# A change to a kernel

A Trainium2 kernel in Tile. Each change is traced through the code before it is run; then its result is given, and at the end why.

## The inputs

From the reference program:

~~~python
D_MODEL = 1024
BATCH = 1
SEQ = 1024
DEPTH = 1
GRID_W = 64
NA_WIDTH = D_MODEL // 2
NA_HEADS = 8
NA_HEAD_DIM = NA_WIDTH // NA_HEADS
WIN_ROWS_MAX = 8
WIN_COLS = 16
POOL_WIDTH = D_MODEL - NA_WIDTH
POOL_WINDOWS = (2, 4, 8, 16)
POOL_GROUPS = len(POOL_WINDOWS)
POOL_GROUP_DIM = POOL_WIDTH // POOL_GROUPS
MIX_WIDTH = NA_WIDTH + POOL_WIDTH
IN_WIDTH = 3 * NA_WIDTH + POOL_WIDTH
D_FF = -(-8 * D_MODEL // (3 * 256)) * 256
EPS = 1e-6
kernel_name = "hybrid_neighbourhood_attn_multiscale_pool_block"
_drawn_inputs = setup_inputs
def setup_inputs(seed: int = 0) -> dict:
    key = jax.random.key(seed)
    ks = jax.random.split(key, 14)
    f32 = jnp.float32
    nrm = lambda k, shape, fan_in: jax.random.normal(k, shape, f32) * fan_in ** -0.5
    gain = lambda k, shape: 1.0 + 0.02 * jax.random.normal(k, shape, f32)
    return {
        "x": jax.random.normal(ks[0], (BATCH, SEQ, D_MODEL), f32),
        "norm1_g": gain(ks[1], (DEPTH, D_MODEL)),
        "w_in": nrm(ks[2], (DEPTH, D_MODEL, IN_WIDTH), D_MODEL),
        "q_norm_g": gain(ks[3], (DEPTH, NA_HEAD_DIM)),
        "k_norm_g": gain(ks[4], (DEPTH, NA_HEAD_DIM)),
        "rpb": 0.1 * jax.random.normal(ks[5], (DEPTH, NA_HEADS, 2 * WIN_ROWS_MAX - 1, 2 * WIN_COLS - 1), f32),
        "w_pool": nrm(ks[6], (DEPTH, POOL_GROUPS, POOL_GROUP_DIM, POOL_GROUP_DIM), POOL_GROUP_DIM),
        "pool_scale": gain(ks[7], (DEPTH, POOL_WIDTH)),
        "w_out": nrm(ks[8], (DEPTH, MIX_WIDTH, D_MODEL), MIX_WIDTH),
        "norm2_g": gain(ks[9], (DEPTH, D_MODEL)),
        "w_gate": nrm(ks[10], (DEPTH, D_MODEL, D_FF), D_MODEL),
        "w_up": nrm(ks[11], (DEPTH, D_MODEL, D_FF), D_MODEL),
        "w_down": nrm(ks[12], (DEPTH, D_FF, D_MODEL), D_FF),
    }
def setup_inputs(seed=0):
    import zlib
    import numpy as np
    out = dict(_drawn_inputs(seed))
    spreads = {}
    factors = {'norm1_g': 4.401,
     'q_norm_g': 8.0,
     'k_norm_g': 8.0,
     'rpb': 17.868,
     'pool_scale': 4.978,
     'norm2_g': 12.57}
    for name, (base, spread) in spreads.items():
        noise = np.random.default_rng([zlib.crc32(name.encode()), seed]).standard_normal(out[name].shape)
        drawn = base * np.exp(spread * noise) if base else spread * noise
        out[name] = __import__('jax').numpy.asarray(drawn.astype(out[name].dtype))
    for name, factor in factors.items():
        out[name] = (out[name] * factor).astype(out[name].dtype)
    return out
~~~

## The kernel

This version passes the check below. Parts that the changes do not touch are left out, as marked.

~~~python
from contextlib import ExitStack
import concourse.bass as bass
import concourse.tile as tile
from concourse import mybir
from concourse._compat import with_exitstack
from concourse.masks import make_identity
F32 = mybir.dt.float32
F32R = mybir.dt.float32r
AF = mybir.ActivationFunctionType
ALU = mybir.AluOpType
AX = mybir.AxisListType
PSUM = bass.MemoryType.PSUM
P = 128
DM = 1024
T = 1024
KC = DM // P
NT = T // P
NPAIR = 4
HD = 64
DFF = 2816
NFC = DFF // P
EPS = 1e-6
NEG = -1.0e30
BIG = 3.0e38
CG0 = [0, 1, 3, 4]
COLPAT = [0, 1, 1, 2]
QR = [[0, 1], [0, 1, 2], [1, 2, 3], [2, 3]]
# ... lines 28 to 37 stand in the diff
    cp = ctx.enter_context(tc.tile_pool(name="cp", bufs=1))
    sp = ctx.enter_context(tc.tile_pool(name="sp", bufs=SLOTS))
    tq = ctx.enter_context(tc.tile_pool(name="tq", bufs=3))
    mmp = ctx.enter_context(tc.tile_pool(name="mmp", bufs=3, space=PSUM))
    ssp = ctx.enter_context(tc.tile_pool(name="ssp", bufs=2, space=PSUM))
    ptp = ctx.enter_context(tc.tile_pool(name="ptp", bufs=2, space=PSUM))
    pop = ctx.enter_context(tc.tile_pool(name="pop", bufs=1, space=PSUM))
    def slot(dt, name, shape=None):
        return sp.tile(shape or [P, 1024], dt, tag="t4", name=name)
    def touch(a):
        nc.gpsimd.memset(a.bitcast(F32)[:, 0:1], 0.0)
    def bank(pool, name):
        return pool.tile([P, 512], F32, tag="b", name=name)
    sm_sb = cp.tile([P, 14], F32, name="sm_sb")
    nc.scalar.dma_start(out=sm_sb, in_=sm)
    g1_sb, psc_sb, gqk = sm_sb[:, 0:8], sm_sb[:, 8:12], sm_sb[:, 12:14]
# ... lines 54 to 70 stand in the diff
        nc.scalar.activation(y, a, AF.Exp, scale=-0.5)
        nc.vector.tensor_tensor(out=a, in0=y, in1=y, op=ALU.mult)
        nc.vector.scalar_tensor_tensor(out=a, in0=a, scalar=-0.5, in1=v, op0=ALU.mult, op1=ALU.mult)
        nc.vector.scalar_tensor_tensor(out=y, in0=a, scalar=1.5, in1=y, op0=ALU.add, op1=ALU.mult)
    def split(h, l, src):
        nc.scalar.copy(h, src)
        nc.vector.tensor_tensor(out=l, in0=src, in1=h.bitcast(F32), op=ALU.subtract)
    raws = {}
    def fetch(key, src, shape, mk=None):
        name = "raw_" + "_".join(str(i) for i in key)
        raws[key] = mk(name) if mk else slot(F32, name, shape)
        nc.sync.dma_start(out=raws[key], in_=src)
# ... lines 83 to 91 stand in the diff
        fetch(("w1", p, kk), w1[p, :, 2 * kk : 2 * kk + 2, :], [P, 2, 384])
    def cook_w1(p, kk):
        hs = slot(F32R, f"w1h_{p}_{kk}", [P, 2, 384])
        ls = slot(F32R, f"w1l_{p}_{kk}", [P, 2, 384])
        cook(("w1", p, kk), hs, ls)
        for i in range(2):
            wp_h[p, 2 * kk + i] = hs[:, i, :]
            wp_l[p, 2 * kk + i] = ls[:, i, :]
    acc = None
    def cook_x(k):
        nonlocal acc
        raw = raws.pop(("x", k))
        h = slot(F32R, f"xh_{k}")
        l = slot(F32R, f"xl_{k}")
        nc.scalar.activation(h, raw, AF.Copy, scale=g1_sb[:, k : k + 1])
        sq = slot(F32, f"xsq_{k}")
        nc.scalar.activation(sq, raw, AF.Square)
        nc.vector.scalar_tensor_tensor(
            out=l, in0=raw, scalar=g1_sb[:, k : k + 1], in1=h.bitcast(F32), op0=ALU.mult, op1=ALU.subtract
        )
        if k:
            nc.gpsimd.tensor_tensor(out=acc, in0=acc, in1=sq, op=ALU.add)
        else:
            acc = sq
# ... lines 116 to 142 stand in the diff
        (kh, kl), qf, (vnh, vnl) = kT[p], qT[p], vn[p]
        v8 = tq.tile([P, 8], F32, name=f"v8_{p}_{tt}", tag="v8")
        y8 = tq.tile([P, 8], F32, name=f"y8_{p}_{tt}", tag="y8")
        for i, ps in enumerate(pss):
            t = 2 * tt + i
            sq = tq.tile([P, 256], F32, name=f"sq_{p}_{t}", tag="sq", bufs=1)
            nc.scalar.activation(sq, ps[:, :256], AF.Square)
            s4 = tq.tile([P, 4], F32, name=f"s4_{p}_{t}", tag="s4")
            nc.vector.tensor_reduce(
                out=s4, in_=sq.rearrange("p (h d) -> p h d", d=HD), axis=AX.X, op=ALU.add
            )
            nc.vector.tensor_scalar(
                out=v8[:, 4 * i : 4 * i + 4],
                in0=s4,
                scalar1=1.0 / HD,
                scalar2=evx[:, t : t + 1],
                op0=ALU.mult,
                op1=ALU.add,
            )
        rsqrt(tq, y8, v8, 8, f"q{p}_{tt}")
        qk = []
        for i, ps in enumerate(pss):
            t = 2 * tt + i
            qn = tq.tile([P, 256], F32, name=f"qn_{p}_{t}", tag="qn", bufs=4)
            nc.vector.tensor_tensor(
                out=qn.rearrange("p (h d) -> p h d", d=HD),
                in0=ps[:, :256].rearrange("p (h d) -> p h d", d=HD),
                in1=y8[:, 4 * i : 4 * i + 4].unsqueeze(2).to_broadcast([P, 4, HD]),
                op=ALU.mult,
            )
            nc.scalar.activation(vnh[:, t, :], ps[:, 256:384], AF.Copy, scale=rstd[:, t : t + 1])
            nc.vector.scalar_tensor_tensor(
                out=vnl[:, t, :],
                in0=ps[:, 256:384],
                scalar=rstd[:, t : t + 1],
                in1=vnh[:, t, :].bitcast(F32),
                op0=ALU.mult,
                op1=ALU.subtract,
# ... lines 181 to 199 stand in the diff
            nc.sync.dma_start(out=s4[0:96, 0], in_=n4[32:128, :, 0, :])
            nc.sync.dma_start(out=s4[96:128, 0], in_=n4[0:32, :, 1, :])
            nc.sync.dma_start(out=s4[0:32, 1], in_=n4[96:128, :, 0, :])
            nc.sync.dma_start(out=s4[32:128, 1], in_=n4[0:96, :, 1, :])
    mixf = {}
    wps = []
    def u_pool(up):
        ones = up.tile([P, P], F32, name="ones", bufs=1)
        nc.gpsimd.memset(ones, 1.0)
        edge = up.tile([P, 4, 16], F32, name="edge", bufs=1)
        for g, w in enumerate(POOL_W):
            h = w // 2
            for t in range(h):
# ... lines 213 to 228 stand in the diff
            wh, wl = wus[g]
            u = up.tile([P, T + 32], F32, name=f"u_{g}", tag="u")
            us[g] = u
            nc.gpsimd.memset(u[:, 0:16], 0.0)
            nc.gpsimd.memset(u[:, T + 16 : T + 32], 0.0)
            uv = u[:, 16 : 16 + T].rearrange("p (r k c e) -> p r c k e", r=4, k=4, c=8)
            rv = rb.rearrange("p (r c k e) -> p r c k e", r=4, c=8, k=4)
            for half in range(2):
                ps = bank(mmp, f"pu_{g}_{half}")
                hs = slice(half * 512, half * 512 + 512)
                for k in range(KC):
                    mm3(ps, wh[:, k], wl[:, k], xh[k][:, hs], xl[k][:, hs], k == 0, k == KC - 1)
                pv = ps.rearrange("p (r c k e) -> p r c k e", r=2, c=8, k=4)
                for i in range(2):
                    R = 2 * half + i
                    nc.vector.tensor_tensor(out=uv[:, R], in0=pv[:, i], in1=rv[:, R], op=ALU.mult)
        def u_win(g):
            u = us[g]
            w = POOL_W[g]
            hw = w // 2
            cur = u
            step = 1
            while step < w:
                nx = up.tile([P, T + 32], F32, name=f"pw_{g}_{step}", tag="pw")
                m = step // 2
                lo, hi = (1, T + 32) if step == 1 else (step, T + 32 - step)
                if step == 1:
                    a, c = cur[:, 0 : T + 31], cur[:, 1 : T + 32]
                else:
                    a, c = cur[:, lo - m : hi - m], cur[:, lo + m : hi + m]
                nc.vector.tensor_tensor(out=nx[:, lo:hi], in0=a, in1=c, op=ALU.add)
                cur = nx
                step *= 2
            o = 16
            nc.vector.tensor_tensor(
                out=cur[:, o : o + hw], in0=cur[:, o : o + hw], in1=edge[:, g, 0:hw], op=ALU.mult
            )
            if hw > 1:
                e0 = o + T - hw + 1
                nc.vector.tensor_tensor(
# ... lines 269 to 271 left out
                    op=ALU.mult,
                )
            d = slot(F32, f"d_{g}")
            dh = slot(F32R, f"dh_{g}")
            dl = slot(F32R, f"dl_{g}")
            nc.vector.scalar_tensor_tensor(
                out=d, in0=cur[:, o : o + T], scalar=1.0 / w, in1=u[:, o : o + T], op0=ALU.mult, op1=ALU.subtract
            )
            split(dh, dl, d)
            y = slot(F32, f"y_{g}")
            yv = y.rearrange("p (r c k e) -> p r k c e", r=4, c=8, k=4)
            wph, wpl = wps[0][:, g], wps[1][:, g]
            for half in range(2):
                ps = bank((ssp, pop)[half], f"py_{g}_{half}")
                hs = slice(half * 512, half * 512 + 512)
                mm3(ps, wph, wpl, dh[:, hs], dl[:, hs], True, True)
                pv = ps.rearrange("p (r k c e) -> p r k c e", r=2, k=4, c=8)
                for i in range(2):
                    nc.scalar.activation(
                        yv[:, 2 * half + i], pv[:, i], AF.Copy, scale=psc_sb[:, g : g + 1]
                    )
            mixf[4 + g] = y
        for g in range(4):
            if g < 2:
                fetch_wu(g + 2)
            fetch_w1(1, g)
            if g < 3:
                cook_wu(g + 1)
            u_mm(g)
            if g:
# ... lines 302 to 314 stand in the diff
        fetch_w1(0, i)
# ... lines 316 to 329 stand in the diff
    proj_alloc(0)
    cook_wu(0)
# ... lines 332 to 498 stand in the diff
    def cook_wo(c2, nh):
        ts_ = [slot(F32R, f"wo_{c2}_{nh}_{nm}", [P, 2, 512]) for nm in range(2)]
        cook(("wo", c2, nh), *ts_)
# ... lines 502 to 539 stand in the diff
        ts_ = slice(t % 4 * P, t % 4 * P + P)
        hf = t // 4
        for i, c in enumerate(cs):
            mm3(
                ps,
                mix[c, hf, 0][:, ts_],
                mix[c, hf, 1][:, ts_],
                wo[c, nh, 0],
                wo[c, nh, 1],
# ... lines 549 to 564 stand in the diff
    nc.sync.dma_start(out=g2b, in_=g2.to_broadcast([P, DM]))
# ... lines 566 to 572 stand in the diff
        nonlocal nbk
        hf = tt // 2
        v = tq.tile([P, 2], F32, name=f"v2_{tt}", tag="v2")
        y = tq.tile([P, 2], F32, name=f"y2_{tt}", tag="y2")
        h2s = []
        for i in range(2):
            t = 2 * tt + i
            h2 = slot(F32, f"h2_{t}")
            ss = tq.tile([P, 1], F32, name=f"s2_{t}", tag="s2")
            nc.scalar.activation(h2, x2[t], AF.Square, accum_out=ss)
            nc.vector.tensor_scalar(
                out=v[:, i : i + 1], in0=ss, scalar1=1.0 / DM, scalar2=EPS, op0=ALU.mult, op1=ALU.add
            )
            h2s.append(h2)
        rsqrt(tq, y, v, 2, f"h{tt}")
        for i in range(2):
            nc.vector.scalar_tensor_tensor(
                out=h2s[i], in0=x2[2 * tt + i], scalar=y[:, i : i + 1], in1=g2b, op0=ALU.mult, op1=ALU.mult
            )
        ts_ = slice(tt % 2 * 256, tt % 2 * 256 + 256)
        for kk in range(4):
            pt = bank(banks2[nbk % 3], f"ht_{tt}_{kk}")
            nbk += 1
# ... lines 596 to 602 stand in the diff
                hT[hf, kk, 0][:, :, ts_], hT[hf, kk, 1][:, :, ts_], pt.rearrange("p (s n) -> p s n", s=2)
            )
    wgu = {}
    ffn_loads = []
    for fc in range(NFC + 2):
        if fc < NFC:
            ffn_loads += [("g", fc), ("u", fc)]
        if fc >= 2:
            ffn_loads.append(("d", fc - 2))
    nfetch = ncook = 0
    def cook_ffn(n):
        nonlocal nfetch, ncook
        for _ in range(n):
            while nfetch < min(ncook + 3, len(ffn_loads)):
                nm, fc = ffn_loads[nfetch]
                src = {"g": wg, "u": wup, "d": wd}[nm][fc]
                fetch((nm, fc), src, [P, DM] if nm == "d" else [P, KC, P])
                nfetch += 1
            nm, fc = ffn_loads[ncook]
            shape = [P, DM] if nm == "d" else [P, KC, P]
            wgu[fc, nm] = (slot(F32R, f"w{nm}h_{fc}", shape), slot(F32R, f"w{nm}l_{fc}", shape))
            cook((nm, fc), *wgu[fc, nm])
            ncook += 1
# ... lines 626 to 635 stand in the diff
    norm2(2)
    norm2(3)
    ring = (mmp, ssp, mmp, ssp, mmp)
    ring8 = (mmp, ssp, ptp, mmp, pop, ssp, mmp, ptp)
    nrk = 0
    def fbank(name):
        nonlocal nrk
        r = ring if nrk < 8 else ring8
        nrk += 1
        return bank(r[nrk % len(r)], name)
    gt = {}
    def gate_up(fc, half):
        hs = slice(half * 512, half * 512 + 512)
        pss = []
        for nm in "gu":
            ps = fbank(f"p{nm}_{fc}_{half}")
            h, l = wgu[fc, nm]
            for k in range(KC):
                mm3(
                    ps,
                    h[:, k],
                    l[:, k],
                    hT[half, k // 2, 0][:, k % 2],
                    hT[half, k // 2, 1][:, k % 2],
                    k == 0,
                    k == KC - 1,
                )
            pss.append(ps)
        sg = tp2.tile([P, 512], F32, name=f"sg_{fc}_{half}", tag="sg")
        nc.scalar.activation(sg, pss[0], AF.Silu)
        nc.vector.tensor_tensor(out=sg, in0=pss[1], in1=sg, op=ALU.mult)
        split(gt[fc][0][:, hs], gt[fc][1][:, hs], sg)
    fc0 = 0
    for gi, gn in enumerate(GROUPS):
        fcs = range(fc0, fc0 + gn)
        for fc in fcs:
            gt[fc] = (slot(F32R, f"gh_{fc}"), slot(F32R, f"gl_{fc}"))
        if gi == 0:
            todo = [(0, 0), (1, 0), (0, 1), (1, 1), (2, 0), (2, 1), (3, 0), (3, 1)]
        else:
            todo = [(fc, half) for fc in fcs for half in range(2)]
        for fc, half in todo:
            if half == 0:
                cook_ffn(3 if fc < NFC - 2 else 1)
            gate_up(fc, half)
        for t in range(NT):
            ts_ = slice(t * P, t * P + P)
            for nh in range(2):
                ns = slice(nh * 512, nh * 512 + 512)
                ps = fbank(f"pd_{gi}_{t}_{nh}")
                for i, fc in enumerate(fcs):
                    mm3(
                        ps,
# ... lines 689 to 695 left out
                nc.vector.tensor_tensor(out=x2[t][:, ns], in0=ps, in1=x2[t][:, ns], op=ALU.add)
                if gi == len(GROUPS) - 1:
                    nc.sync.dma_start(out=out[t][:, ns], in_=x2[t][:, ns])
        fc0 += gn
def _tau(a):
    return a.reshape(4, 4, 8, 8, -1).transpose(0, 2, 1, 3, 4).reshape(T, -1)
def _bias_layout(np, rpb):
# ... lines 703 to 706 left out
    out = np.empty((NPAIR, 3, P, BW), rpb.dtype)
    for b, pat in ((0, 0), (1, 1), (3, 2)):
        for Q in (0, 1, 3):
            rs = QR[Q]
            n = np.arange(len(rs) * P)
            key_row = (rs[0] + n // P) * 4 + n // 8 % 4
            key_col = (CG0[b] + n // 32 % 4) * 8 + n % 8
            row, col = 4 * Q + rq, 16 * b + 8 * cg + c8
            r0, c0 = np.clip(row - 4, 0, 8)[:, None], np.clip(col - 8, 0, 48)[:, None]
            ok = (key_row >= r0) & (key_row < r0 + 8) & (key_col >= c0) & (key_col < c0 + 16)
            ri = np.where(ok, key_row - row[:, None] + 7, 15)
            ci = np.where(ok, key_col - col[:, None] + 15, 31)
            for pr in range(NPAIR):
                out[pr, pat, :, BCOL[Q] : BCOL[Q] + n.size] = pad[(2 * pr + j)[:, None], ri, ci]
    return out
def kernel(
    x, norm1_g, w_in, q_norm_g, k_norm_g, rpb, w_pool, pool_scale, w_out, norm2_g, w_gate, w_up, w_down
):
    import numpy as np
    import concourse.bacc as bacc
    from concourse.bass_utils import run_bass_kernel_spmd
    c = np.ascontiguousarray
    xt = c(_tau(np.asarray(x)[0]))
    w = np.asarray(w_in)[0].reshape(KC, P, 4, 4, P)
    w1 = w[:, :, :3].transpose(3, 1, 0, 2, 4).reshape(NPAIR, P, KC, 384)
    wu = w[:, :, 3].transpose(2, 1, 0, 3)
    col = lambda a: np.asarray(a)[0].reshape(KC, P, NFC, P).transpose(2, 1, 0, 3)
    small = [np.asarray(norm1_g)[0].reshape(KC, P), np.asarray(pool_scale)[0].reshape(4, P)]
    small += [np.tile(np.asarray(g)[0], 2)[None] for g in (q_norm_g, k_norm_g)]
    arrays = {
        "xT": c(xt.T).reshape(KC, P, T),
        "xt": xt.reshape(NT, P, DM),
        "w1": c(w1),
        "wu": c(wu),
        "rpbx": _bias_layout(np, np.asarray(rpb)[0]),
        "wpool": c(np.asarray(w_pool)[0].transpose(1, 0, 2)),
        "wout": c(np.asarray(w_out)[0].reshape(4, 2, P, 2, 512).transpose(0, 3, 2, 1, 4)),
        "wg": c(col(w_gate)),
        "wup": c(col(w_up)),
        "wd": c(np.asarray(w_down)[0]).reshape(NFC, P, DM),
        "g2": c(np.asarray(norm2_g)),
        "sm": c(np.concatenate([g.T for g in small], axis=1)),
# ... lines 749 to 754 left out
    out = nc.dram_tensor("out_x", (NT, P, DM), F32, kind="ExternalOutput").ap()
# ... lines 756 to 763 left out
~~~

## The check

Each version is built for the chip and then run in the instruction-level simulator with its race detector on. The run must end, and the outputs must be finite and agree with the reference within bounds. A version can fail by a data race, a semaphore race, a deadlock, NaN or inf, wrong values, a read of memory that it has not written, or a refusal by the build. The simulator fills memory that was never written with NaN and refuses most reads of bytes that still belong to an earlier tile. Tile gives a tile its slot at its first write; tiles of one tag take their slots in the order in which the code first writes them, while other ready work may be reordered; a deadlock over slots is found when the kernel is built.

## Change 1, to the kernel above

~~~diff
--- before.py
+++ after.py
@@ -28,10 +28,10 @@
 RQ = [[0, 1], [0, 1, 2], [1, 2, 3], [2, 3]]
 BCOL = [0, 256, 256, 640]
 BW = 896
-PBASE = [0, 2, 4, 6]
+LAG = 2
 POOL_W = [2, 4, 8, 16]
 GROUPS = [4, 4, 4, 4, 3, 3]
-SLOTS = 43
+SLOTS = 45
 @with_exitstack
 def hybrid_block(ctx, tc, xT, xt, w1, wu, rpbx, wpool, wout, wg, wup, wd, g2, sm, out):
     nc = tc.nc
@@ -54,17 +54,18 @@
     qscale = cp.tile([P, 1], F32, name="qscale")
     ident = cp.tile([P, P], F32, name="ident")
     make_identity(nc, ident)
-    qbd = []
-    for i in range(2):
-        pair = []
-        for s in "hl":
-            q_ = cp.tile([P, 4, 2, 64], F32R, name=f"qbd{s}{i}")
-            nc.gpsimd.memset(q_.bitcast(F32), 0.0)
-            pair.append(q_)
-        qbd.append(pair)
     vx = cp.tile([P, NT], F32, name="vx")
     evx = cp.tile([P, NT], F32, name="evx")
     rstd = cp.tile([P, NT], F32, name="rstd")
+    pin = False
+    def mm(*a, **k):
+        i = nc.tensor.matmul(*a, **k)
+        if pin:
+            tc.keep_in_program_order(i)
+    def tr(*a):
+        i = nc.tensor.transpose(*a)
+        if pin:
+            tc.keep_in_program_order(i)
     def rsqrt(pool, y, v, n, nm):
         a = pool.tile([P, n], F32, name=f"rsq_{nm}", tag=f"rsq{n}")
         nc.scalar.activation(a, v, AF.Ln)
@@ -83,9 +84,9 @@
     def cook(key, h, l):
         split(h, l, raws.pop(key))
     def mm3(ps, lh, ll, rh, rl, start, stop):
-        nc.tensor.matmul(ps, lh, rh, start=start, stop=False)
-        nc.tensor.matmul(ps, lh, rl, start=False, stop=False)
-        nc.tensor.matmul(ps, ll, rh, start=False, stop=stop)
+        mm(ps, lh, rh, start=start, stop=False)
+        mm(ps, lh, rl, start=False, stop=False)
+        mm(ps, ll, rh, start=False, stop=stop)
     xh, xl = [], []
     wp_h, wp_l = {}, {}
     def fetch_w1(p, kk):
@@ -116,27 +117,24 @@
         xh.append(h)
         xl.append(l)
     kT, qT, vn, vs = {}, {}, {}, {}
-    def proj_mm(p, t, ps, ks):
-        for k in ks:
-            mm3(
-                ps[:, :384],
-                xh[k][:, t * P : t * P + P],
-                xl[k][:, t * P : t * P + P],
-                wp_h[p, k],
-                wp_l[p, k],
-                k == 0,
-                k == KC - 1,
-            )
+    def proj_mm(p, t, ps, k):
+        mm3(
+            ps[:, :384],
+            xh[k][:, t * P : t * P + P],
+            xl[k][:, t * P : t * P + P],
+            wp_h[p, k],
+            wp_l[p, k],
+            k == 0,
+            k == KC - 1,
+        )
     def proj_alloc(p):
         qf = slot(F32, f"qf_{p}")
         kh = slot(F32R, f"kh_{p}")
         kl = slot(F32R, f"kl_{p}")
         vnh = slot(F32R, f"vnh_{p}", [P, NT, P])
         vnl = slot(F32R, f"vnl_{p}", [P, NT, P])
-        vsh = slot(F32R, f"vsh_{p}", [P, 2, 4, P])
-        vsl = slot(F32R, f"vsl_{p}", [P, 2, 4, P])
-        kT[p], qT[p], vn[p], vs[p] = (kh, kl), qf, (vnh, vnl), (vsh, vsl)
-        for a in (qf, kh, kl, vnh[:, 0], vnl[:, 0], vsh[:, 0, 0], vsl[:, 0, 0]):
+        kT[p], qT[p], vn[p] = (kh, kl), qf, (vnh, vnl)
+        for a in (qf, kh, kl, vnh[:, 0], vnl[:, 0]):
             touch(a)
     qks = {}
     def proj_evac_a(p, tt, pss):
@@ -181,19 +179,20 @@
             )
             qk.append(qn)
         qks[p, tt] = qk
-    def proj_evac_b(p, tt):
+    def proj_evac_b(p, tt, pool=ptp):
         (kh, kl), qf = kT[p], qT[p]
         qk = qks.pop((p, tt))
-        pt = bank(ptp, f"qkt_{p}_{tt}")
+        pt = bank(pool, f"qkt_{p}_{tt}")
         for s in range(2):
             for i in range(2):
-                nc.tensor.transpose(
+                tr(
                     pt[:, s * 256 + i * P : s * 256 + i * P + P], qk[i][:, s * P : s * P + P], ident
                 )
         c = slice(tt * 256, tt * 256 + 256)
         nc.scalar.activation(qf[:, c], pt[:, 0:256], AF.Copy, scale=qscale)
         split(kh[:, c], kl[:, c], pt[:, 256:512])
     def proj_shift(p):
+        vs[p] = tuple(slot(F32R, f"vs{n}_{p}", [P, 2, 4, P]) for n in "hl")
         for nat, sh in zip(vn[p], vs[p]):
             n4 = nat.bitcast(F32).rearrange("p (r c) n -> p r c n", c=2)
             s4 = sh.bitcast(F32)
@@ -213,16 +212,16 @@
                 nc.gpsimd.memset(edge[:, g, t : t + 1], w / float(t + h))
             for t in range(1, h):
                 nc.gpsimd.memset(edge[:, g, 8 + t : 9 + t], w / float(w - t))
-        rb = up.tile([P, T], F32, name="rstd_bc", bufs=1)
+        rb = slot(F32, "rstd_bc")
         for half in range(2):
-            ps = bank(mmp, f"rb_{half}")
-            dg = up.tile([P, 4, P], F32, name=f"dg_{half}", tag="dg", bufs=2)
+            ps = bank(ssp, f"rb_{half}")
+            dg = up.tile([P, 4, P], F32, name=f"dg_{half}", tag="dg", bufs=1)
             for i in range(4):
                 t = 4 * half + i
                 nc.vector.tensor_scalar(
                     out=dg[:, i], in0=ident, scalar1=rstd[:, t : t + 1], scalar2=None, op0=ALU.mult
                 )
-            nc.tensor.matmul(ps, ones, dg.rearrange("p i n -> p (i n)"), start=True, stop=True)
+            mm(ps, ones, dg.rearrange("p i n -> p (i n)"), start=True, stop=True)
             nc.vector.tensor_copy(rb[:, half * 512 : half * 512 + 512], ps)
         us = {}
         def u_mm(g):
@@ -302,13 +301,23 @@
                 u_win(g - 1)
                 cook_w1(1, g - 1)
         cook_w1(1, 3)
-        u_win(3)
+        return u_win
     wus = {}
     def fetch_wu(g):
         fetch(("wu", g), wu[g], [P, KC, P])
     def cook_wu(g):
         wus[g] = (slot(F32R, f"wuh_{g}", [P, KC, P]), slot(F32R, f"wul_{g}", [P, KC, P]))
         cook(("wu", g), *wus[g])
+    sq_ = ExitStack()
+    qp = sq_.enter_context(tc.tile_pool(name="qp", bufs=1))
+    qbd = []
+    for i in range(2):
+        pair = []
+        for s in "hl":
+            q_ = qp.tile([P, 4, 2, 64], F32R, name=f"qbd{s}{i}")
+            nc.gpsimd.memset(q_.bitcast(F32), 0.0)
+            pair.append(q_)
+        qbd.append(pair)
     su = ExitStack()
     up = su.enter_context(tc.tile_pool(name="up", bufs=2))
     for i in range(4):
@@ -316,14 +325,12 @@
         fetch(("x", 2 * i), xT[2 * i], [P, T])
         fetch(("x", 2 * i + 1), xT[2 * i + 1], [P, T])
         if i == 3:
-            wpr = up.tile([P, 4, P], F32, name="wpr", bufs=1)
-            nc.sync.dma_start(out=wpr, in_=wpool)
+            fetch(("wp",), wpool, [P, 4, P])
     fetch_wu(0)
     for i in range(4):
         cook_w1(0, i)
         cook_x(2 * i)
         cook_x(2 * i + 1)
-    wps += [up.tile([P, 4, P], F32R, name=f"wp{i}", bufs=1) for i in range(2)]
     one1 = up.tile([P, 1], F32, name="one1", bufs=1)
     nc.gpsimd.memset(one1, 1.0)
     fetch_wu(1)
@@ -332,167 +339,213 @@
     NO = 6
     pj = [bank(pl, f"pj_0_{t}") for t, pl in enumerate((mmp, mmp, mmp, ssp, ssp, pop))]
     for k in range(KC):
+        if k == KC - 1:
+            ss_ps = pj[0][:, 384 : 384 + NT]
+            for t in range(NT):
+                mm(
+                    ss_ps[:, t : t + 1],
+                    acc[:, t * P : t * P + P],
+                    one1,
+                    start=False,
+                    stop=True,
+                    skip_group_check=True,
+                )
+            nc.vector.tensor_scalar(
+                out=vx, in0=ss_ps, scalar1=1.0 / DM, scalar2=EPS, op0=ALU.mult, op1=ALU.add
+            )
+            nc.vector.tensor_scalar(out=evx, in0=vx, scalar1=EPS, scalar2=None, op0=ALU.mult)
+            rsqrt(tq, rstd, vx, NT, "x")
+            nc.vector.scalar_tensor_tensor(
+                out=qscale, in0=gqk[:, 0:1], scalar=-(HD**-0.5), in1=gqk[:, 1:2], op0=ALU.mult, op1=ALU.mult
+            )
         for t in range(NO):
-            proj_mm(0, t, pj[t], (k,))
-    ss_ps = pj[0][:, 384 : 384 + NT]
-    for t in range(NT):
-        nc.tensor.matmul(
-            ss_ps[:, t : t + 1],
-            acc[:, t * P : t * P + P],
-            one1,
-            start=False,
-            stop=True,
-            skip_group_check=True,
-        )
-    nc.vector.tensor_scalar(out=vx, in0=ss_ps, scalar1=1.0 / DM, scalar2=EPS, op0=ALU.mult, op1=ALU.add)
-    nc.vector.tensor_scalar(out=evx, in0=vx, scalar1=EPS, scalar2=None, op0=ALU.mult)
-    rsqrt(tq, rstd, vx, NT, "x")
-    nc.vector.scalar_tensor_tensor(
-        out=qscale, in0=gqk[:, 0:1], scalar=-(HD**-0.5), in1=gqk[:, 1:2], op0=ALU.mult, op1=ALU.mult
-    )
-    for tt in range(3):
+            proj_mm(0, t, pj[t], k)
+    for t in (6, 7):
+        pj.append(bank(ptp, f"pj_0_{t}"))
+        for k in range(KC):
+            proj_mm(0, t, pj[t], k)
+    for tt in range(4):
         proj_evac_a(0, tt, pj[2 * tt : 2 * tt + 2])
-        if tt < 2:
-            pj.append(bank((ptp, mmp)[tt], f"pj_0_{NO + tt}"))
-            proj_mm(0, NO + tt, pj[-1], range(KC))
-        proj_evac_b(0, tt)
-    proj_evac_a(0, 3, pj[6:8])
-    proj_evac_b(0, 3)
-    proj_shift(0)
-    split(wps[0], wps[1], wpr)
-    u_pool(up)
-    su.close()
-    sa = ExitStack()
-    ap = sa.enter_context(tc.tile_pool(name="ap", bufs=1))
-    tp = sa.enter_context(tc.tile_pool(name="tp", bufs=3))
+        proj_evac_b(0, tt, (mmp, ssp, pop, ptp)[tt])
+    wp_hl = slot(F32R, "wp_hl", [P, 2, 4, P])
+    wps += [wp_hl[:, 0], wp_hl[:, 1]]
+    cook(("wp",), *wps)
+    u_win = u_pool(up)
     def attn_alloc(p):
         mf = slot(F32, f"mixf_{p}")
         mixf[p] = mf
         touch(mf)
+        proj_shift(p)
     nbs = {}
-    def attn_block(p, b):
-        mf = mixf[p]
+    def load_bias(p, b):
+        if b == 2:
+            nbs[p, 2] = nbs[p, 1]
+            return
+        nb = ap.tile([P, BW], F32, name=f"nb_{p}_{b}", tag="nb", bufs=2)
+        nc.sync.dma_start(out=nb, in_=rpbx[p, COLPAT[b]])
+        nc.gpsimd.tensor_scalar(out=nb, in0=nb, scalar1=-1.0, scalar2=1.0, op0=ALU.mult, op1=ALU.mult)
+        nbs[p, b] = nb
+    def spread_q(p, b):
+        qv = qT[p].rearrange("p (q b i) -> p q b i", q=4, b=4)
+        bh, bl = qbd[b % 2]
+        for qs in (slice(0, 2), slice(2, 4)):
+            for j in range(2):
+                pr = slice(64 * j, 64 * j + 64)
+                nc.scalar.copy(bh[pr, qs, j, :], qv[pr, qs, b, :])
+                nc.gpsimd.tensor_tensor(
+                    out=bl[pr, qs, j, :],
+                    in0=qv[pr, qs, b, :],
+                    in1=bh[pr, qs, j, :].bitcast(F32),
+                    op=ALU.subtract,
+                )
+    units = [(p, b, Q) for p in range(NPAIR) for b in range(4) for Q in range(4)]
+    es, pts, pos = {}, {}, {}
+    def scores(p, b, Q):
         kh, kl = (a.rearrange("p (r n) -> p r n", n=256) for a in kT[p])
-        qv = qT[p].rearrange("p (q b i) -> p q b i", q=4, b=4)
-        mv = mf.rearrange("p (q b i) -> p q b i", q=4, b=4)
-        if b != 2:
-            nb = ap.tile([P, BW], F32, name=f"nb_{p}_{b}", tag="nb", bufs=2)
-            nc.sync.dma_start(out=nb, in_=rpbx[p, COLPAT[b]])
-            nc.gpsimd.tensor_scalar(out=nb, in0=nb, scalar1=-1.0, scalar2=1.0, op0=ALU.mult, op1=ALU.mult)
-            nbs[p] = nb
-        nb = nbs[p]
         bh, bl = qbd[b % 2]
-        for j in range(2):
-            pr = slice(64 * j, 64 * j + 64)
-            nc.scalar.copy(bh[pr, :, j, :], qv[pr, :, b, :])
-            nc.gpsimd.tensor_tensor(
-                out=bl[pr, :, j, :], in0=qv[pr, :, b, :], in1=bh[pr, :, j, :].bitcast(F32), op=ALU.subtract
-            )
-        pth = tp.tile([P, 10, P], F32R, name=f"pth_{p}_{b}", tag="pth", bufs=2)
-        ptl = tp.tile([P, 10, P], F32R, name=f"ptl_{p}_{b}", tag="ptl", bufs=2)
+        nb = nbs[p, b]
         c0 = CG0[b] * 32
-        for Q in range(4):
-            rs = QR[Q]
-            n = len(rs) * P
-            ps = bank(ssp, f"s_{p}_{b}_{Q}")
-            rsl = slice(rs[0], rs[-1] + 1)
-            qh_ = bh[:, Q].rearrange("p j i -> p (j i)")
-            ql_ = bl[:, Q].rearrange("p j i -> p (j i)")
-            kh_, kl_ = kh[:, rsl, c0 : c0 + P], kl[:, rsl, c0 : c0 + P]
-            mm3(ps[:, :n], qh_, ql_, kh_, kl_, True, True)
-            e = tp.tile([P, 384], F32, name=f"e_{p}_{b}_{Q}", tag="e", bufs=4)
-            m = tp.tile([P, 1], F32, name=f"m_{p}_{b}_{Q}", tag="m")
-            nc.vector.tensor_tensor_reduce(
-                out=e[:, :n],
-                in0=ps[:, :n],
-                in1=nb[:, BCOL[Q] : BCOL[Q] + n],
-                scale=1.0,
-                scalar=BIG,
-                op0=ALU.add,
-                op1=ALU.min,
-                accum_out=m,
-            )
-            sm = tp.tile([P, 1], F32, name=f"sm_{p}_{b}_{Q}", tag="sm")
-            nc.scalar.activation(e[:, :n], e[:, :n], AF.Exp, bias=m, scale=-1.0, accum_out=sm)
-            r = tp.tile([P, 1], F32, name=f"r_{p}_{b}_{Q}", tag="r")
-            nc.vector.reciprocal(r, sm)
-            nc.vector.tensor_scalar(out=e[:, :n], in0=e[:, :n], scalar1=r, scalar2=None, op0=ALU.mult)
-            pt = bank(ptp, f"pt_{p}_{b}_{Q}")
-            for i in range(len(rs)):
-                nc.tensor.transpose(pt[:, i * P : i * P + P], e[:, i * P : i * P + P], ident)
-            at = [0, 1, 4, 7][Q]
-            sel = slice(at, at + 2 * len(rs) - 1, 2)
-            pv = pt[:, :n].rearrange("p (r i) -> p r i", i=P)
-            split(pth[:, sel, :], ptl[:, sel, :], pv)
-        po = bank(pop, f"po_{p}_{b}")
-        first = True
-        order = (1, 2, 0, 3)
-        for R in order:
-            q0 = RQ[R][0]
-            nq = len(RQ[R])
-            base = [0, 2, 5, 8][R]
-            if b == 0 or b == 3:
-                vh, vl = (a[:, 2 * R + (b == 3), :] for a in vn[p])
-            else:
-                vh, vl = (a[:, b - 1, R, :] for a in vs[p])
-            dst = po[:, q0 * P : (q0 + nq) * P]
-            ph = pth[:, base : base + nq, :].rearrange("p a i -> p (a i)")
-            pl = ptl[:, base : base + nq, :].rearrange("p a i -> p (a i)")
-            last = R == order[-1]
-            nc.tensor.matmul(dst, vh, ph, start=first, stop=False, skip_group_check=True)
-            nc.tensor.matmul(dst, vh, pl, start=False, stop=False, skip_group_check=True)
-            nc.tensor.matmul(dst, vl, ph, start=False, stop=last, skip_group_check=True)
-            first = False
-        pv = po.rearrange("p (q j i) -> p q j i", q=4, j=2)
-        for j in range(2):
-            pr = slice(64 * j, 64 * j + 64)
-            nc.scalar.copy(mv[pr, :, b, :], pv[pr, :, j, :])
-    def proj(p):
+        rs = QR[Q]
+        n = len(rs) * P
+        ps = bank(ssp, f"s_{p}_{b}_{Q}")
+        rsl = slice(rs[0], rs[-1] + 1)
+        mm3(
+            ps[:, :n],
+            bh[:, Q].rearrange("p j i -> p (j i)"),
+            bl[:, Q].rearrange("p j i -> p (j i)"),
+            kh[:, rsl, c0 : c0 + P],
+            kl[:, rsl, c0 : c0 + P],
+            True,
+            True,
+        )
+        e = tp.tile([P, 384], F32, name=f"e_{p}_{b}_{Q}", tag="e", bufs=4)
+        m = tp.tile([P, 1], F32, name=f"m_{p}_{b}_{Q}", tag="m")
+        nc.vector.tensor_tensor_reduce(
+            out=e[:, :n],
+            in0=ps[:, :n],
+            in1=nb[:, BCOL[Q] : BCOL[Q] + n],
+            scale=1.0,
+            scalar=BIG,
+            op0=ALU.add,
+            op1=ALU.min,
+            accum_out=m,
+        )
+        sm = tp.tile([P, 1], F32, name=f"sm_{p}_{b}_{Q}", tag="sm")
+        nc.scalar.activation(e[:, :n], e[:, :n], AF.Exp, bias=m, scale=-1.0, accum_out=sm)
+        r = tp.tile([P, 1], F32, name=f"r_{p}_{b}_{Q}", tag="r")
+        nc.vector.reciprocal(r, sm)
+        nc.vector.tensor_scalar(out=e[:, :n], in0=e[:, :n], scalar1=r, scalar2=None, op0=ALU.mult)
+        es[p, b, Q] = e
+    def transposes(p, b, Q):
+        e = es.pop((p, b, Q))
+        rs = QR[Q]
+        n = len(rs) * P
+        pt = bank(ptp, f"pt_{p}_{b}_{Q}")
+        for i in range(len(rs)):
+            tr(pt[:, i * P : i * P + P], e[:, i * P : i * P + P], ident)
+        for R in rs:
+            if (p, b, R) not in pts:
+                pts[p, b, R] = [
+                    tp.tile([P, len(RQ[R]), P], F32R, name=f"pt{h}_{p}_{b}_{R}", tag=f"pt{h}{R}", bufs=1)
+                    for h in "hl"
+                ]
+        for i, R in enumerate(rs):
+            h, l = (a[:, Q - RQ[R][0], :] for a in pts[p, b, R])
+            split(h, l, pt[:, i * P : i * P + P])
+    def values(p, b, R):
+        if R == 0:
+            pos[p, b] = bank(pop, f"po_{p}_{b}")
+        po = pos[p, b]
+        q0 = RQ[R][0]
+        nq = len(RQ[R])
+        if b == 0 or b == 3:
+            vh, vl = (a[:, 2 * R + (b == 3), :] for a in vn[p])
+        else:
+            vh, vl = (a[:, b - 1, R, :] for a in vs[p])
+        dst = po[:, q0 * P : (q0 + nq) * P]
+        ph, pl = (a.rearrange("p a i -> p (a i)") for a in pts.pop((p, b, R)))
+        mm(dst, vh, ph, start=R == 0, stop=False, skip_group_check=True)
+        mm(dst, vh, pl, start=False, stop=False, skip_group_check=True)
+        mm(dst, vl, ph, start=False, stop=R == 3, skip_group_check=True)
+        if R == 3:
+            mv = mixf[p].rearrange("p (q b i) -> p q b i", q=4, b=4)
+            pv = po.rearrange("p (q j i) -> p q j i", q=4, j=2)
+            for j in range(2):
+                pr = slice(64 * j, 64 * j + 64)
+                nc.scalar.copy(mv[pr, :, b, :], pv[pr, :, j, :])
+    def step(u):
+        if u < len(units):
+            p, b, Q = units[u]
+            if b == 0 and Q == 0:
+                attn_alloc(p)
+            nxt = units[u + 4 - Q] if u + 4 - Q < len(units) else None
+            if nxt and Q == 1:
+                load_bias(*nxt[:2])
+            if nxt and Q == 2:
+                spread_q(*nxt[:2])
+            scores(p, b, Q)
+        if 0 <= u - LAG < len(units):
+            transposes(*units[u - LAG])
+        if 0 <= u - LAG - 1 < len(units):
+            p, b, Q = units[u - LAG - 1]
+            for R in ((), (0,), (1,), (2, 3))[Q]:
+                values(p, b, R)
+    late = []
+    def flush():
+        while late:
+            proj_evac_b(late.pop(), 3)
+    def g_proj(p):
         proj_alloc(p)
-        pss = {}
-        for t in range(NT + 1):
-            if t < NT:
-                pss[t] = bank(mmp, f"pj_{p}_{t}")
-                proj_mm(p, t, pss[t], range(KC))
-                if t % 2:
-                    proj_evac_a(p, t // 2, (pss[t - 1], pss[t]))
-            if t and t % 2 == 0:
-                proj_evac_b(p, t // 2 - 1)
+        pss = [bank(mmp, f"pj_{p}_{t}") for t in range(3)]
+        n = 0
+        for kk in range(4):
+            for t in range(3):
+                for k in (2 * kk, 2 * kk + 1):
+                    proj_mm(p, t, pss[t], k)
+                    n += 1
+                    if n == 10:
+                        flush()
+                    yield
+        proj_evac_a(p, 0, pss[:2])
+        for t in range(3, NT):
+            pss.append(bank(mmp, f"pj_{p}_{t}"))
+            for k in range(KC):
+                proj_mm(p, t, pss[t], k)
+                yield
+            if t % 2:
+                proj_evac_a(p, t // 2, pss[t - 1 : t + 1])
+                if t < 7:
+                    proj_evac_b(p, t // 2 - 1)
             if p + 1 < NPAIR:
-                if t in (3, 5):
-                    fetch_w1(p + 1, (t - 3) // 2)
-                if t in (5, 7):
-                    cook_w1(p + 1, (t - 5) // 2)
-        proj_shift(p)
+                if t == 5:
+                    fetch_w1(p + 1, 0)
+                if t == 6:
+                    cook_w1(p + 1, 0)
+        proj_evac_b(p, 2)
+        late.append(p)
         if p + 1 < NPAIR:
-            fetch_w1(p + 1, 2)
-            fetch_w1(p + 1, 3)
-            cook_w1(p + 1, 2)
-            cook_w1(p + 1, 3)
-    for p in range(2):
-        attn_alloc(p)
-        for b in range(4):
-            attn_block(p, b)
-        proj(p + 1)
-    attn_alloc(2)
-    attn_block(2, 0)
-    attn_block(2, 1)
-    proj(3)
+            for i in range(1, 4):
+                fetch_w1(p + 1, i)
+                cook_w1(p + 1, i)
     mix = {}
-    def split_mix(cs):
-        for hf in range(2):
-            for nm in range(2):
-                s_ = slot(F32R, f"mx_{cs[0]}_{hf}_{nm}", [P, 2, 512]) if len(cs) == 2 else None
-                for i, c in enumerate(cs):
-                    mix[c, hf, nm] = s_[:, i] if s_ is not None else None
-        if len(cs) == 1:
+    def alloc_mix(cs):
+        if len(cs) == 2:
+            for hf in range(2):
+                for nm in range(2):
+                    s_ = slot(F32R, f"mx_{cs[0]}_{hf}_{nm}", [P, 2, 512])
+                    for i, c in enumerate(cs):
+                        mix[c, hf, nm] = s_[:, i]
+        else:
             for nm in range(2):
                 s_ = slot(F32R, f"mx_{cs[0]}_{nm}")
                 for hf in range(2):
                     mix[cs[0], hf, nm] = s_[:, 512 * hf : 512 * hf + 512]
-        for c in cs:
-            for hf in range(2):
-                split(mix[c, hf, 0], mix[c, hf, 1], mixf[c][:, 512 * hf : 512 * hf + 512])
+    def split_mix(c, hf):
+        src = mixf[c][:, 512 * hf : 512 * hf + 512]
+        nc.vector.tensor_copy(mix[c, hf, 0], src)
+        nc.gpsimd.tensor_tensor(
+            out=mix[c, hf, 1], in0=src, in1=mix[c, hf, 0].bitcast(F32), op=ALU.subtract
+        )
     wo = {}
     def fetch_wo(c2, nh):
         fetch(("wo", c2, nh), wout[c2, nh], [P, 2, 512])
@@ -502,38 +555,6 @@
         for i in range(2):
             for nm in range(2):
                 wo[2 * c2 + i, nh, nm] = ts_[nm][:, i]
-    attn_alloc(3)
-    for c2 in (2, 3):
-        fetch_wo(c2, 0)
-    attn_block(2, 2)
-    split_mix((4, 5))
-    cook_wo(2, 0)
-    fetch_wo(0, 0)
-    attn_block(2, 3)
-    split_mix((6, 7))
-    cook_wo(3, 0)
-    fetch_wo(1, 0)
-    split_mix((0, 1))
-    cook_wo(0, 0)
-    split_mix((2,))
-    cook_wo(1, 0)
-    x2 = [slot(F32, f"x2_{t}") for t in range(NT)]
-    for t in range(4):
-        nc.sync.dma_start(out=x2[t], in_=xt[t])
-    for c2 in (2, 3):
-        fetch_wo(c2, 1)
-    attn_block(3, 0)
-    cook_wo(2, 1)
-    fetch_wo(0, 1)
-    attn_block(3, 1)
-    cook_wo(3, 1)
-    fetch_wo(1, 1)
-    attn_block(3, 2)
-    cook_wo(0, 1)
-    cook_wo(1, 1)
-    attn_block(3, 3)
-    for t in range(4, 8):
-        nc.sync.dma_start(out=x2[t], in_=xt[t])
     def w_out(t, nh, cs, n):
         ps = bank(mmp, f"pw_{t}_{nh}_{n}")
         ns = slice(nh * 512, nh * 512 + 512)
@@ -549,16 +570,100 @@
                 i == 0,
                 i == len(cs) - 1,
             )
+            yield
         nc.vector.tensor_tensor(out=x2[t][:, ns], in0=ps, in1=x2[t][:, ns], op=ALU.add)
-    seven = (4, 5, 6, 7, 0, 1, 2)
-    for nh in range(2):
+    six = (4, 5, 6, 7, 0, 1)
+    eight = six + (2, 3)
+    x2 = []
+    def g_dense():
+        for p in range(1, 4):
+            yield from g_proj(p)
+        for c2 in (2, 3, 0):
+            fetch_wo(c2, 0)
+        for cs in ((4, 5), (6, 7), (0, 1)):
+            alloc_mix(cs)
+            cook_wo(cs[0] // 2, 0)
+            for c in cs:
+                split_mix(c, 0)
+        x2.extend(slot(F32, f"x2_{t}") for t in range(NT))
         for t in range(4):
-            w_out(t, nh, seven, 0)
+            nc.sync.dma_start(out=x2[t], in_=xt[t])
+        yield "wo"
+        gs = [w_out(t, 0, six, 0) for t in range(3)]
+        for i in range(len(six)):
+            for g in gs:
+                next(g)
+                yield
+        for g in gs:
+            next(g, None)
+        for c2 in (2, 3):
+            fetch_wo(c2, 1)
+        yield from w_out(3, 0, six, 0)
+        cook_wo(2, 1)
+        fetch_wo(0, 1)
+        cook_wo(3, 1)
+        cook_wo(0, 1)
+        for c2 in (1,):
+            fetch_wo(c2, 0)
+            fetch_wo(c2, 1)
+        for t in range(4):
+            yield from w_out(t, 1, six, 0)
+            for c in six[2 * t : 2 * t + 2]:
+                split_mix(c, 1)
+            nc.sync.dma_start(out=x2[4 + t], in_=xt[4 + t])
+            if t == 1:
+                cook_wo(1, 0)
+                alloc_mix((2,))
+                split_mix(2, 0)
+            if t == 2:
+                cook_wo(1, 1)
+                split_mix(2, 1)
+        for t in (4, 5):
+            gs[t - 4] = w_out(t, 0, eight, 2)
+            for _ in six:
+                next(gs[t - 4])
+                yield
+        tail.extend(gs[:2])
+    tail = []
+    def run(n):
+        for _ in range(n):
+            if next(dense, "end") in ("wo", "end"):
+                return True
+        return False
+    dense = g_dense()
+    pin = True
+    run(20)
+    u_win(3)
+    su.close()
+    sa = ExitStack()
+    ap = sa.enter_context(tc.tile_pool(name="ap", bufs=1))
+    tp = sa.enter_context(tc.tile_pool(name="tp", bufs=3))
+    load_bias(0, 0)
+    spread_q(0, 0)
+    for u in range(len(units) + LAG + 1):
+        if u < len(units) and u % 16 == 0:
+            flush()
+        step(u)
+        if u < 43:
+            run(4)
+        elif u == 43:
+            run(1000)
+        elif u > 46:
+            run(3)
+    run(1000)
+    pin = False
     sa.close()
-    split_mix((3,))
+    sq_.close()
+    alloc_mix((3,))
+    for hf in range(2):
+        split_mix(3, hf)
     for t in range(4):
         for nh in range(2):
-            w_out(t, nh, (3,), 1)
+            for _ in w_out(t, nh, (2, 3), 1):
+                pass
+    for g in tail:
+        for _ in g:
+            pass
     sx = ctx.enter_context(tc.tile_pool(name="sx", bufs=1))
     tp2 = ctx.enter_context(tc.tile_pool(name="tp2", bufs=2))
     g2b = slot(F32, "g2b")
@@ -566,7 +671,9 @@
     hT = {}
     for nm in range(2):
         for kk in range(4):
-            hT[0, kk, nm] = sx.tile([P, 2, 512], F32R, name=f"hT_0_{kk}_{nm}")
+            nm_ = f"hT_0_{kk}_{nm}"
+            mk = slot(F32R, nm_, [P, 2, 512]) if nm and kk == 3 else sx.tile([P, 2, 512], F32R, name=nm_)
+            hT[0, kk, nm] = mk
     banks2 = (ptp, ptp, pop)
     nbk = 0
     def norm2(tt):
@@ -596,7 +703,7 @@
             for s in range(2):
                 for i in range(2):
                     k = 2 * kk + s
-                    nc.tensor.transpose(
+                    tr(
                         pt[:, s * 256 + i * P : s * 256 + i * P + P], h2s[i][:, k * P : k * P + P], ident
                     )
             split(
@@ -626,10 +733,10 @@
     norm2(0)
     norm2(1)
     cook_ffn(4)
-    eight = seven + (3,)
     for nh in range(2):
-        for t in range(4, 8):
-            w_out(t, nh, eight, 2)
+        for t in range(6 - 2 * nh, 8):
+            for _ in w_out(t, nh, eight, 2):
+                pass
     for nm in range(2):
         for kk in range(4):
             hT[1, kk, nm] = slot(F32R, f"hT_1_{kk}_{nm}", [P, 2, 512])
~~~

### Trace

**Step 1. The diff in order.**
- Constants: PBASE is dropped, LAG = 2 is added, SLOTS goes from 43 to 45.
- qbd moves from `cp` to a pool `qp`. `mm`/`tr` wrap the PE instructions and call `tc.keep_in_program_order` while `pin` is true.
- `proj_mm` takes a single k. vs is allocated in `proj_shift`. `proj_evac_b` gets a pool argument.
- rb, the raw pool weights and wp_hl become t4 slots; dg drops to one buffer; `u_win(3)` is deferred.
- First projection: six banks, then two ptp banks; the sum of squares moves before the last k.
- Attention splits into `load_bias`, `spread_q`, `scores`, `transposes`, `values`, driven by `step(u)`, u = 0..66. P tiles are per R, one buffer per tag.
- `g_proj`/`g_dense` are generators advanced by `run`; the last evacuation of a pair goes through `late`/`flush`.
- Output projection splits into six plus two chunks. One hT tile moves to a slot; norm2 uses `tr`.

**Step 2. Space.** Pools in the attention phase, KiB: t4 180, qp 8, nb 7, e 6, P tiles (2+3+3+2)·512·2 = 10, sq and qn 5, ident 0.5, about 216.5. The passing version has 172 + 8 + 7 + 6 + 20 + 5 + 0.5 = 218.5. The FFN phase has 180 + 28 + 4 + 5.5 = 217.5 against 221.5 before. The up phase is smaller. Each phase fits within what the passing version already allocated.

**Step 3. First projection.** Do the sums in pj[0] columns 384..391 survive? The k = 0 matmul on pj[0] has start=True and comes earlier; it clears the bank's bits. The sums use start=False on cleared columns, so they overwrite, as the Trainium skill's PSUM page states for a matmul without `first_mm` on clear bits. The later k = 7 matmuls touch only columns 0..383. All eight banks are held by pj, and `proj_evac_b(0, 0, mmp)` needs a bank that `proj_evac_a(0, 0, ...)` has released before it in the code. No cycle here.

**Step 4. Attention indices.** For Q = 1, `QR[1]` = [0,1,2] and `a[:, Q - RQ[R][0], :]` gives 1, 1, 0. For Q = 3 it gives 2 (R=2) and 1 (R=3). Values for R = 0 run at Q = 1, when Q 0 and 1 are transposed; R = 1 at Q = 2; R = 2, 3 at Q = 3. `start=R == 0` clears the bank; R = 1 accumulates on columns 0..255 and overwrites 256..383; R = 2 opens 384..511. Sums are right.

P tiles have one buffer: the next block's Q = 0 writes R 0 and 1, whose earlier readers were issued one step or more before. R = 2 is rewritten one step after values(2, 3). The e tag needs three live tiles of four. These buffers rotate safely.

**Step 5. Slots.** Could the t4 ring lock? At call 65 (after step 11) live: x 16, pair 0 with vs and mixf 8, pair 1 5, pool outputs 4, w1 8 = 41. proj_alloc(2) adds 5, and qf_0 is released by `spread_q(0, 3)` at u = 10: 45.

At call 129 (after step 27) the same sum has mixf_0 in addition: 42 + 5 − 1 = 46. The touch of vnl_3 therefore waits for vs_1, last read by values of (1, 2) at u = 30. Does any pinned matmul before that need vnl_3? Its first real use is `proj_evac_a(3, 0, ...)` after 24 calls of g_proj(3), at u = 33, and the next t4 request is attn_alloc(2) at u = 32. It is a stall, with no cycle.

At u = 32: 42 + 3 = 45. The later wo phase peaks near `cook_wo(1, 1)`, after about step 61. There the last tile may wait for vs_3, released at u = 62; the intervening w_out matmuls do not use it. No deadlock is found.

**Step 6. When is each pair's q complete before `spread_q` reads it?** `spread_q(p+1, 0)` is emitted when Q = 2 of b = 3: u = 14, 30, 46. `proj_evac_b(p, 3)` writes `qf[:, 768:1024]`, and it is deferred: `late.append(p)` at the end of g_proj. It runs in `flush()`, called at `n == 10` of the *next* g_proj or at `u % 16 == 0`.

One g_proj yields 24 + 5·8 = 64 times.
- Pair 1: flush comes in call 74. Before step 14 the calls number 20 + 4·14 = 76. Written in time.
- Pair 2: flush in call 138. Before step 30: 20 + 120 = 140. Written in time.
- Pair 3: there is no g_proj(4). After u = 42 the calls number 20 + 4·43 = 192 = 3·64. At u = 43 `run(1000)` makes call 193, which resumes g_proj(3), executes `late.append(p)`, and proceeds in g_dense to `yield "wo"`, where `run` returns. g_dense contains no flush. Steps 44, 45 and 46 run no dense work.

**Step 7. Following pair 3.** Step 46 is unit (2, 3, 2); `nxt = units[48]` = (3, 0, 0), so `spread_q(3, 0)` executes `nc.scalar.copy(bh[pr, qs, j, :], qv[pr, qs, b, :])` with qs = slice(2, 4). In `"p (q b i) -> p q b i"` one q is 256 columns, so q = 3, b = 0 is columns 768..831 of qf_3. Who wrote them? `touch(qf)` writes column 0 only. `proj_evac_b(3, tt)` for tt 0, 1, 2 writes columns 0..767. The write of 768..1023 is emitted by `flush()` at u = 48, after this read in the code.

Can the schedule save it? Dependencies follow the traced order, so the later write is ordered behind the read as write after read. The read thus finds the slot's previous tile or nothing, on every schedule. qf_3 takes a recycled t4 slot, so its columns still hold an earlier tile's bytes.

**Step 8. Remaining places.** kT of pair 3 is read first at u = 48, after the flush, and vn of pair 3 is complete by `proj_evac_a(3, 3, ...)`. The tail generators hold two of three mmp banks and the (2, 3) pass uses the third. The GpSimd instructions added in `split_mix` and `spread_q` read SBUF only, which obeys the PSUM page's rule that GpSimd cannot access PSUM.

**Step 9. Weighing.** The certain fault is the read of columns 768..831 of qf_3 by `spread_q(3, 0)` at u = 46, two steps before the flush that writes them. It does not depend on timing. The slot ring is tight, and a build-time deadlock is the only thing that could come earlier; the counts show stalls without a cycle. The forecast is a refused read of memory that the tile has not written.

Verdict before the run: it reads memory that it has not written, or goes out of bounds (chance of passing: 4 in 100).

### Result

The version read memory that it had not written, or went out of bounds.

~~~text
RuntimeError: Attempt to read data for sbuf tensor qf_3_2538 (id: 448) accessed memory that's potentially conflicting with
  - dh_3_1047 (line 46, id: 166)
~~~

## Trying a fix

Steps 6 and 7 found it: qf_3, in the message, is what `spread_q(3, 0)` reads at u = 46, before the flush at u = 48, and dh_3 is the slot's earlier tile. The repair can flush pair 3 after call 193 and before `step(46)`.

~~~diff
--- before.py
+++ after.py
@@ -642,5 +642,5 @@
     spread_q(0, 0)
     for u in range(len(units) + LAG + 1):
-        if u < len(units) and u % 16 == 0:
+        if u < len(units) and u % 16 == 14:
             flush()
         step(u)
~~~

At u = 46 the list `late` holds pair 3 since u = 43, so columns 768 to 1023 of qf_3 are written before `spread_q(3, 0)`. At u = 14, 30 and 62 the list is empty. The flush takes no t4 slot, only a ptp bank that earlier transposes release, so a new deadlock is unlikely. The simulation had stopped before the output projection and FFN, where a second fault could still show. Chance of passing: 88 in 100.

The patched version passed the check.

The run confirms that pair 3's last evacuation now precedes its first prefetching read; the patched version was not run on a chip. The patch cures the fault by moving the loop's flush two steps earlier. It keeps the deferral and the prefetch, and gives up two steps of slack for pair 3. A `flush()` just before `spread_q(*nxt[:2])` in `step` would serve as well.

## Why change 1 failed

The simulator refuses most reads of bytes that still belong to an earlier tile, this one included; the check states that rule. The code settles the order, since a writer issued after the reader cannot supply it. Before the change, `proj(3)` emitted every `proj_evac_b` itself and returned before `attn_block(3, 0)`. A chip would be harmed too (not run): pair 3 would score part of its queries from stale bytes.

The trace in hindsight. Steps 6 and 7 decided it and hold: 192 = 3·64 calls after u = 42, the append in the next call, no dense work in steps 44 to 46. Step 7's recycled slot is confirmed by the message.

The result also settles step 5's doubt: the simulator ran, so the build found no slot deadlock at 45 slots, even with the 46 counted at call 129. The build also found room for the pools, as step 2 expected, though it printed no sizes to compare with step 2's sums. The patched version bears out the bank and P-tile readings of steps 3, 4 and 8 under the check.

To carry over. When a software pipeline defers a stage's last write to its successor, trace the last stage, which has no successor, and compare the call that flushes it with the earliest prefetching read, here two steps before the block that uses the data.
